# A change to a kernel

A Trainium2 kernel in raw Bass. Each change is traced through the code before it is run; then its result is given, and at the end why.

## The inputs

From the reference program:

~~~python
D_MODEL = 1024
BATCH = 1
SEQ = 512
DEPTH = 2
DEC_BATCH = 8
DEC_SEQ = 8
PAST_LEN = 2048
PAGE_SIZE = 128
N_EVEN = (DEPTH + 1) // 2
N_ODD = DEPTH // 2
EPS = 1e-6
CHUNK = 128
A_W = D_MODEL // 2
A_G = 4
A_C = A_W // A_G
B_W = D_MODEL // 2
HB = 8
NB = B_W // HB
W_LORA = 64
A_LORA = 64
G_LORA = 128
P_B = 3 * B_W + W_LORA + A_LORA + G_LORA
GN_EPS = 64e-5
C_W = D_MODEL // 2
NBLK = 8
BW = C_W // NBLK
CONV_W = 4
LRU_C = 8.0
H_D = 8
HD = 64
N_KV = 2
H_I = 8
D_I = 32
TOPK_MAX = 256
Q_BLOCK = 128
P_D = H_D * HD + 2 * N_KV * HD + H_I * D_I + D_I + H_I
ROPE_THETA = 500000.0
P_EVEN = 2 * A_W + P_B
P_ODD = 2 * C_W + P_D
MEM = 256
XH = 4
XHD = D_MODEL // XH
D_FF = ((8 * D_MODEL // 3 + 255) // 256) * 256
kernel_name = 'hybrid_gmlp_rwkv7_rglru_dsa_decode_step'
~~~

The reference program's inputs, by name, type and shape:

~~~text
x_prompt: float32 [1, 512, 1024]
x_sample: float32 [8, 8, 1024]
mem_prompt: float32 [1, 256, 1024]
state_rwkv: float32 [1, 8, 8, 64, 64]
state_rwkv_shift: float32 [1, 8, 1792]
state_lru_h: float32 [1, 8, 512]
state_lru_conv: float32 [1, 8, 3, 512]
cache_attn_k: float32 [1, 160, 128, 2, 64]
cache_attn_v: float32 [1, 160, 128, 2, 64]
cache_attn_kidx: float32 [1, 160, 128, 32]
cache_mem_k: float32 [2, 8, 256, 4, 256]
cache_mem_v: float32 [2, 8, 256, 4, 256]
page_table: int32 [8, 16]
norm_mix: float32 [2, 1024]
norm_x: float32 [2, 1024]
norm_mem: float32 [2, 1024]
norm_ffn: float32 [2, 1024]
norm_final: float32 [1024]
w_xq: float32 [2, 1024, 1024]
w_xk: float32 [2, 1024, 1024]
w_xv: float32 [2, 1024, 1024]
w_xo: float32 [2, 1024, 1024]
w_ff_gate: float32 [2, 1024, 2816]
w_ff_up: float32 [2, 1024, 2816]
w_ff_down: float32 [2, 2816, 1024]
e_w_in: float32 [1, 1024, 2816]
e_w_out: float32 [1, 1024, 1024]
a_ln_g: float32 [1, 512]
a_ln_b: float32 [1, 512]
a_ws: float32 [1, 4, 128, 128]
a_bs: float32 [1, 4, 128]
b_mu: float32 [1, 1792]
b_w0: float32 [1, 512]
b_wB: float32 [1, 64, 512]
b_a0: float32 [1, 512]
b_aB: float32 [1, 64, 512]
b_gB: float32 [1, 128, 512]
b_kk: float32 [1, 512]
b_ka: float32 [1, 512]
b_rk: float32 [1, 8, 64]
b_gn_g: float32 [1, 512]
b_gn_b: float32 [1, 512]
o_w_in: float32 [1, 1024, 2088]
o_w_out: float32 [1, 1024, 1024]
c_conv_w: float32 [1, 4, 512]
c_conv_b: float32 [1, 512]
c_wx: float32 [1, 8, 64, 64]
c_bx: float32 [1, 512]
c_wa: float32 [1, 8, 64, 64]
c_ba: float32 [1, 512]
c_lambda: float32 [1, 512]
~~~

## The kernel

This version passes the check below. Parts that the changes do not touch are left out, as marked.

~~~python
from contextlib import ExitStack
import numpy as np
import concourse.bass as bass
from concourse import mybir
ALU = mybir.AluOpType
ACT = mybir.ActivationFunctionType
F32 = mybir.dt.float32
I32 = mybir.dt.int32
F32R = mybir.dt.float32r
AX_X = mybir.AxisListType.X
ds = bass.ds
P = 128
D = 1024
KT = D // P
TP, NS, LS = 512, 8, 8
TS = NS * LS
T = TP + TS
# ... lines 18 to 21 left out
MEM = 256
XH, XHD = 4, 256
DFF = 2816
FT = DFF // P
# ... lines 26 to 32 left out
SLOTS = 4
SLOT = 1408
# ... lines 35 to 39 left out
EW_T, OW_T = 22, 17
# ... lines 41 to 104 left out
def rotary(head, theta=500000.0):
    rot = head // 4
    half = rot // 2
# ... lines 108 to 132 left out
        self.base, self.per, self.k = self.n, per, 0
# ... lines 134 to 137 left out
class Gemm:
    blocks = 0
    outs = 0
    def __init__(self, src, n_out, kt, per_out=1):
        self.src, self.n_out, self.kt, self.per_out = src, n_out, kt, per_out
        self.g0, self.o0 = Gemm.blocks, Gemm.outs
        self.n = n_out * per_out
        Gemm.blocks += self.n
        Gemm.outs += n_out
        self.g1, self.o1 = Gemm.blocks, Gemm.outs
    def steps(self):
        at, left = 0, self.n
        if self.g0 == 0:
            yield 0, SLOTS, 1
            at, left = SLOTS, left - SLOTS
        if left // SLOTS:
            yield at, SLOTS, left // SLOTS
        at += left // SLOTS * SLOTS
        if left % SLOTS:
            yield at, left % SLOTS, 1
def build(nc, a, out):
    Gemm.blocks = Gemm.outs = 0
    ctx = ExitStack()
    sems = {}
    def S(name):
        if name not in sems:
            sems[name] = ctx.enter_context(nc.semaphore(name))
        return sems[name]
    with ctx:
# ... lines 167 to 169 left out
        with nc.sbuf_tensor("PJ", [P, EW_T * T], F32) as PJt:
            pass
        HGH = ctx.enter_context(nc.sbuf_tensor("hidden_high", [P, FT * T], F32R))[:, :].rearrange("p (k t) -> p k t", k=FT)
        PJ = PJt[:, :].rearrange("p (k t) -> p k t", k=EW_T)
        with ExitStack() as other_stages:
            def for_other_stages(name, width):
                return other_stages.enter_context(nc.sbuf_tensor(name, [P, width], F32))
            PMt = for_other_stages("PM", 14 * T)
# ... lines 178 to 182 left out
        PM = PMt[:, :].rearrange("p (k t) -> p k t", k=14)
        H = Ht[:, :].rearrange("p (k t) -> p k t", k=KT)
        ring = sb("ring", SLOTS * SLOT)[:, :].rearrange("p (s n) -> p s n", s=SLOTS)
        par = sb("par", NPAR)
        ones = sb("ones", P)
        eps = sb("eps", 4)
        PT = ctx.enter_context(nc.sbuf_tensor("PT", [1, NS * NPG], I32))
        with nc.sbuf_tensor("SC", [P, 13720], F32) as SC:
            pass
        SPt = ctx.enter_context(nc.sbuf_tensor("split", [P, 2 * KT * T + 4 * D], F32R))
        HH = SPt[:, 0:KT * T].rearrange("p (k t) -> p k t", k=KT)
        HL = SPt[:, KT * T:2 * KT * T].rearrange("p (k t) -> p k t", k=KT)
        DW = FT // 2 * P
        DWH, DWL = (SPt[:, 2 * DW * x:2 * DW * (x + 1)].rearrange("p (s n) -> p s n", s=2) for x in range(2))
        WH, WL = (SPt[:, 2 * KT * T + 2 * D * x:2 * KT * T + 2 * D * (x + 1)].rearrange("p (s n) -> p s n", s=2) for x in range(2))
        ps = ctx.enter_context(nc.psum_tensor("ps", [P, 8, 512], F32))
# ... lines 199 to 201 left out
        def G(name, k=0):
            o, _ = PCOL[name]
            return par[:, o + k:o + k + 1]
        def two(ap):
            return ap.rearrange("p (a b) -> p a b", a=2)
        def pair(b):
            return ps[:, b:b + 2, 0:HT]
# ... lines 209 to 224 stand in the diff
            g.s0, g.h0 = blocks_split, tiles_split
# ... lines 226 to 231 stand in the diff
            for at, k, reps in g.steps():
                def body(it):
                    for j in range(k):
                        b = g.g0 + at + j
                        if b >= SLOTS or reps > 1:
                            sp.wait_ge(S("block_done"), it * SLOTS + (b - SLOTS + 1))
                        sp.dma_start(ring[:, b % SLOTS, 0:w], src[it * SLOTS + (at + j)]).then_inc(S(f"slot{b % SLOTS}"), 16)
                if reps == 1:
                    body(0)
                else:
                    with sp.Fori(0, reps) as it:
                        body(it)
        def product(pe, g, rhs, norm=None):
            for at, k, reps in g.steps():
                def body(it):
                    for j in range(k):
                        b = g.g0 + at + j
# ... lines 249 to 251 left out
                        pe.wait_ge(S(f"slot{b % SLOTS}"), it * 16 + 16 * (b // SLOTS + 1))
                        if sub == 0 and (o >= 2 or reps > 1):
                            pe.wait_ge(S("out_taken"), it * outs + (o - 1))
                        for kt in range(g.kt):
                            if norm is not None and at == 0 and j == 0:
                                pe.wait_ge(S("normed"), KT * norm + kt + 1)
# ... lines 258 to 262 left out
                        mm.then_inc(S("block_done"), 1)
# ... lines 264 to 268 left out
        def take(dve, g, dst, add):
            for at, k, reps in g.steps():
                def body(it):
                    for j in range(k):
# ... lines 273 to 276 left out
                        bank = 2 * ((g.o0 + o) % 2)
                        dve.wait_ge(S("block_done"), it * SLOTS + (b + 1))
                        d = dst[:, ds(it * (SLOTS // g.per_out) + o, 1), :].rearrange("p o (a b) -> p (o a) b", a=2)
                        if add:
                            nc.vector.tensor_tensor(d, pair(bank), d, ALU.add).then_inc(S("out_taken"), 1)
                        else:
                            nc.vector.tensor_copy(d, pair(bank)).then_inc(S("out_taken"), 1)
# ... lines 284 to 300 left out
        def split_product(pe, g, free=None):
            def body(it, c):
# ... lines 303 to 306 left out
                elif o >= 2:
                    pe.wait_ge(S("out_taken"), it * 4 + (o - 1))
                for kt in range(KT):
                    if c == 0:
                        pe.wait_ge(S("h_low"), g.h0 + kt + 1)
# ... lines 312 to 316 left out
                mm.then_inc(S("block_done"), 1)
            rounds(pe, g, body)
        def high(act, g, it, c):
            b = g.g0 + c
            act.wait_ge(S(f"slot{b % SLOTS}"), it * 16 + 16 * (b // SLOTS + 1))
            if b >= 2:
                act.wait_ge(S("block_done"), it * 4 + (b - 1))
            nc.scalar.activation(g.w_parts[0][:, c % 2, :], ring[:, b % SLOTS, 0:g.kt * P], ACT.Copy).then_inc(S("w_high"), 1)
# ... lines 325 to 329 left out
        def split_high(act, g, ready=None, step=None, after=None):
            for c in range(2):
                high(act, g, 0, c)
            for k in range(KT):
                if ready:
                    ready(k)
                nc.scalar.activation(HH[:, k, :], H[:, k, :], ACT.Copy).then_inc(S("h_high"), 1)
            def body(it, c):
                act.wait_ge(S("block_done"), it * 4 + (g.g0 + c + 1))
# ... lines 339 to 353 left out
        def split_take(dve, g, dst=None, add=False, step=None, after=None):
            def take_one(it, c):
                bank = 2 * ((g.o0 + c) % 2)
                dve.wait_ge(S("block_done"), it * 4 + (g.g0 + c + 1))
                d = dst[:, ds(it * 4 + c, 1), :].rearrange("p o (a b) -> p (o a) b", a=2)
                if add:
                    nc.vector.tensor_tensor(d, pair(bank), d, ALU.add).then_inc(S("out_taken"), 1)
                else:
                    nc.vector.tensor_copy(d, pair(bank)).then_inc(S("out_taken"), 1)
# ... lines 363 to 374 left out
        def norm_act(act, n, x_ready):
            x_ready(act)
            for k in range(0, KT, 2):
                nc.scalar.activation(SQ[:, k, :], X[:, k, :], ACT.Square).then_inc(S("square_even"), 1)
            act.wait_ge(S("norm_sum"), n + 1)
            nc.scalar.activation(two(RMS), pair(4), ACT.Sqrt, bias=eps[:, 0:1], scale=1.0 / D).then_inc(S("norm_root"), 1)
# ... lines 381 to 387 left out
        def norm_dve(dve, n, x_ready, gain, link, g=None):
# ... lines 389 to 403 left out
        def taken(g):
            return lambda eng: eng.wait_ge(S("out_taken"), g.o1)
# ... lines 406 to 416 left out
        def a_act(act):
# ... lines 418 to 421 left out
            nc.scalar.activation(two(A_MU), pair(6), ACT.Sqrt, bias=eps[:, 0:1], scale=1.0 / AW).then_inc(S("a_root"), 1)
        def column_sums(pe, src, bank, lhsT, n=4):
# ... lines 424 to 428 left out
        def a_pe(pe):
            pe.wait_ge(S("a_gelu"), 1)
            column_sums(pe, A_V, 4, ones[:, :]).then_inc(S("a_products"), 1)
            pe.wait_ge(S("a_squares"), 1)
            column_sums(pe, A_SQ, 6, ones[:, :]).then_inc(S("a_products"), 1)
# ... lines 434 to 504 left out
        def b_pre_dve(dve, link):
# ... lines 506 to 532 left out
            for k in range(4):
                nc.vector.tensor_scalar(KI[:, k, :], K[:, k, :], G("k_k", k), None, ALU.mult).then_inc(S("b_kk"), 1)
# ... lines 535 to 553 left out
        def b_pre_act(act):
# ... lines 555 to 560 left out
            for k in range(4):
                nc.scalar.activation(two(KD[:, k, :]), pair(2 * k), ACT.Sigmoid, bias=G("w0", k)).then_inc(S("b_sig"), 1)
            act.wait_ge(S("b_products"), 2)
            for k in range(4):
                nc.scalar.activation(two(BI[:, k, :]), pair(2 * k), ACT.Sigmoid, bias=G("a0", k)).then_inc(S("b_sig"), 1)
# ... lines 566 to 570 left out
            nc.scalar.activation(RD, LC, ACT.Exp, scale=-1.0).then_inc(S("b_decay"), 1)
# ... lines 572 to 594 left out
                    mm = nc.tensor.matmul(ps[:, 2 * k + h, 0:HT], C("heads"), src[:, k, h * HT:(h + 1) * HT],
                                          start=True, stop=True)
# ... lines 597 to 605 left out
        def mm4(bank, lhsT, rhs, start=True, stop=True):
# ... lines 607 to 674 left out
        def chunk_act(act, n, levels, sample):
            act.wait_ge(S("c_turned"), n + 1)
            nc.scalar.activation(TM.rearrange("p x q n -> p x (q n)"), ps[:, 0:4, :], ACT.Copy).then_inc(S("c_tm"), 1)
            for l in range(1, levels):
                for s, qs in enumerate(STREAMS):
                    act.wait_ge(S("c_ymm"), 2 * (5 * n + l) + (s - 1))
                    nc.scalar.activation(Yb[:, qs], stream(3 * s, s), ACT.Copy).then_inc(S("c_y"), 1)
            act.wait_ge(S("c_w1mm"), n + 1)
            nc.scalar.activation(W1, banks(6), ACT.Copy).then_inc(S("c_w1"), 1)
# ... lines 684 to 686 left out
            nc.scalar.activation(KD[:, :, ds(n * 64, 64)], ps[:, 5, 0:256].rearrange("p (q t) -> p q t", q=4),
                                 ACT.Copy).then_inc(S("c_yout"), 1)
# ... lines 689 to 693 left out
        def spread_x(x, n, k):
            spread(XB[:, x], (KD, BI, KI, V)[x][:, :, ds(n * 64 + 64 * k, 64)]).then_inc(S("c_spread"), 1)
        def chunk_rest(n, k):
            nc.vector.tensor_copy(RDc, RD[:, :, ds(n * 64 + 64 * k, 64)]).then_inc(S("c_spread"), 1)
# ... lines 698 to 757 left out
        READ = [(W1b, Sbb), (Ub2, Vb2)]
        WRITE = [(Ub2, Vb2), (W1b, Sbb)]
        def sample_state_dve(dve, link):
            def operands(b, i):
# ... lines 762 to 765 left out
                spread(st, S0[:, ds(b + i, 1), :, :].rearrange("p o q n -> p (o q) n")).then_inc(S("s_operands"), 1)
# ... lines 767 to 801 left out
        def b_post_dve(dve, link):
# ... lines 803 to 811 left out
            for k in range(4):
                nc.vector.scalar_tensor_tensor(LC[:, k, :], R[:, k, :], G("r_k", k), K[:, k, :], ALU.mult, ALU.mult)\
# ... lines 814 to 817 left out
            nc.vector.tensor_tensor(RD, RD, GT, ALU.mult).then_inc(S("b_out"), 1)
# ... lines 819 to 826 left out
            head_sums(LC).then_inc(S("b_products"), 1)
        def b_post_act(act):
            act.wait_ge(S("b_products"), 6)
# ... lines 830 to 838 stand in the diff
        SKt, SVt = PJt[:, 8 * T:8 * T + 4096], PMt[:, 0:4096]
        SKs = [SKt[:, 2048 * i:2048 * (i + 1)].rearrange("p (k m) -> p k m", k=KT) for i in range(2)]
        SVs = [SVt[:, 2048 * i:2048 * (i + 1)].rearrange("p (j n) -> p j n", j=2) for i in range(2)]
        XP = PMt[:, 4096:5120].rearrange("p (i m) -> p i m", i=4)
        XPT = PMt[:, 5120:6144].rearrange("p (j q) -> p j q", j=2)
        XQS = PMt[:, 6144:7168].rearrange("p (d q) -> p d q", d=2)
        XVS = PMt[:, 7168:7680].rearrange("p (j n) -> p j n", j=2)
        XST = PMt[:, 7680:7700]
        YQZ = [SC[:, 10752 + 256 * i:10752 + 256 * (i + 1)].rearrange("p (k c) -> p k c", k=KT) for i in range(2)]
        YP = [SC[0:32, 11264 + 256 * i:11264 + 256 * (i + 1)] for i in range(2)]
        YPT = [SC[:, 11776 + 64 * i:11776 + 64 * (i + 1)].rearrange("p (j c) -> p j c", j=2) for i in range(2)]
        YST = SC[0:32, 11904:11912]
# ... lines 851 to 869 stand in the diff
                def body(it):
                    for j in range(k):
                        b = g.g0 + at + j
                        o = g.o0 + at + j
                        pe.wait_ge(S(f"slot{b % SLOTS}"), it * 16 + 16 * (b // SLOTS + 1))
                        pe.wait_ge(S("out_taken"), it * SLOTS + (o - 1))
                        bank = ps[:, 2 * (o % 2), 0:MEM]
                        for half in range(1 if keys else 2):
                            for kt in range(KT):
                                w = ring[:, b % SLOTS, kt * P:(kt + 1) * P]
                                if keys:
                                    mm = nc.tensor.matmul(bank, w, MN[:, kt, :], start=(kt == 0), stop=(kt == KT - 1))
                                else:
                                    mm = nc.tensor.matmul(bank[:, half * P:(half + 1) * P], MN[:, kt, half * P:(half + 1) * P],
                                                          w, start=(kt == 0), stop=(kt == KT - 1))
                        mm.then_inc(S("block_done"), 1)
                assert k == SLOTS
                with pe.Fori(0, reps) as it:
                    body(it)
        def memory_take(dve, g, keys):
            for at, k, reps in g.steps():
                with dve.Fori(0, reps) as it:
                    for j in range(k):
                        b = g.g0 + at + j
                        dve.wait_ge(S("block_done"), it * SLOTS + (b + 1))
                        bank = ps[:, 2 * ((g.o0 + at + j) % 2), 0:MEM]
                        if keys:
                            d = MK[:, ds(it * SLOTS + (at + j), 1), :].rearrange("p o m -> p (o m)")
                            nc.vector.tensor_copy(d, bank).then_inc(S("out_taken"), 1)
                        else:
                            d = MV[:, :, ds(it * (SLOTS * P) + (at + j) * P, P)]
                            nc.vector.tensor_copy(d, bank.rearrange("p (j n) -> p j n", j=2)).then_inc(S("out_taken"), 1)
        def cross_pool(pool, l):
            taken([G_EOUT, G_OOUT][l])(pool)
            for i in range(2):
# ... lines 905 to 910 stand in the diff
                nc.gpsimd.tensor_copy(XQS, XQ[:, ds(h * 2, 2), 0:TP]).then_inc(S("x_q"), 1)
                for i in range(2):
                    pool.wait_ge(S("y_logits"), h * 2 + max(8 * l + i - 1, 0) + CREDIT)
                    for hh in range(XH):
                        q = XQ[:, 2 * hh:2 * hh + 2, ds(h * (2 * LS) + (TP + i * LS), LS)]
                        nc.gpsimd.tensor_copy(YQZ[i][:, 2 * hh:2 * hh + 2, LS * hh:LS * hh + LS], q).then_inc(S("y_q"), 1)
                pool.wait_ge(S("x_outmm"), n + CREDIT)
                nc.gpsimd.tensor_copy(XVS, MV[:, :, ds(h * XHD, XHD)]).then_inc(S("x_v"), 1)
        def cross_pe(pe, l):
            def x_logits(h, k):
# ... lines 921 to 923 left out
                for i in range(4):
                    for d in range(2):
                        mm = nc.tensor.matmul(ps[:, i // 2, (i % 2) * MEM:(i % 2 + 1) * MEM], XQS[:, d, i * P:(i + 1) * P],
# ... lines 927 to 939 left out
            def turn(h, last):
# ... lines 941 to 966 left out
                for i in range(2):
                    pe.wait_ge(S(f"sv{i}"), h * 16 + 16 * (4 * l + 1))
                    for d in range(KT):
                        for j in range(2):
                            mm = nc.tensor.matmul(ps[:, 7 - i, 256 + d * LS:256 + (d + 1) * LS],
                                                  SVs[i][:, j, d * P:(d + 1) * P],
                                                  YPT[i][:, j, (d // 2) * LS:(d // 2 + 1) * LS],
# ... lines 974 to 979 stand in the diff
            turn(XH - 1, True)
        def cross_dve(dve, l, link):
# ... lines 982 to 986 left out
            def y_maxima(h, i):
                m = h * 2 + (8 * l + i)
                dve.wait_ge(S("y_logits"), m + 1 + CREDIT)
                link(nc.vector.tensor_reduce(YST[:, 4 * i:4 * i + 1], ps[0:32, 6, 0:MEM], AX_X, ALU.max))
                nc.vector.tensor_scalar(YST[:, 4 * i + 1:4 * i + 2], YST[:, 4 * i:4 * i + 1], -XSC, None, ALU.mult)\
                  .then_inc(S("y_bias"), 1)
            def turn(h, last):
# ... lines 994 to 1013 left out
                for i in range(2):
# ... lines 1015 to 1017 left out
                    nc.vector.tensor_copy(H[:, :, ds(h * (2 * LS) + (TP + i * LS), LS)], o).then_inc(S("y_out"), 1)
# ... lines 1019 to 1024 left out
        def cross_act(act, l):
            def x_exp(h, k):
# ... lines 1027 to 1029 left out
                for i in range(4):
                    nc.scalar.activation(XP[:, i, :], ps[:, i // 2, (i % 2) * MEM:(i % 2 + 1) * MEM], ACT.Exp,
                                         bias=XST[:, 4 + i:5 + i], scale=XSC, accum_out=XST[:, 8 + i:9 + i])\
# ... lines 1033 to 1054 left out
        def gate_act(act, l):
            g, d = LD[l]["gu"], LD[l]["d"]
            def silu(it, c):
                if c % 2 == 0:
                    act.wait_ge(S("h_low"), it * 2 + (d.h0 + c // 2 - 1))
                    nc.scalar.activation(two(SGt[:, c // 2 % 2, :]), pair(2 * ((g.o0 + c) % 2)), ACT.Silu).then_inc(S("silu"), 1)
            def high_part(it, c):
                if c % 2:
                    act.wait_ge(S("out_taken"), it * 4 + (g.o0 + c + 1))
                    nc.scalar.activation(hidden(HGH, it, c), SGt[:, c // 2 % 2, :], ACT.Copy).then_inc(S("h_high"), 1)
            split_high(act, g, normed_tiles(act, 2 + 3 * l), silu, high_part)
        def gate_dve(dve, l):
            g, d = LD[l]["gu"], LD[l]["d"]
            def times_up(it, c):
                if c % 2:
                    dve.wait_ge(S("silu"), it * 2 + (FT * l + c // 2 + 1) + CREDIT)
                    dve.wait_ge(S("block_done"), it * 4 + (g.g0 + c + 1))
                    gate = two(SGt[:, c // 2 % 2, :])
                    nc.vector.tensor_tensor(gate, pair(2 * ((g.o0 + c) % 2)), gate, ALU.mult).then_inc(S("out_taken"), 2)
# ... lines 1074 to 1079 left out
        def down_pe(pe, l):
            g = LD[l]["d"]
            pe.wait_ge(S("h_low"), g.h0 + FT)
            def body(it, c):
                o, sub = g.o0 + c // 2, c % 2
                pe.wait_ge(S("w_low"), it * 4 + (g.s0 + c + 1))
                if sub == 0:
                    pe.wait_ge(S("out_taken"), it * 2 + (o - 1))
# ... lines 1088 to 1093 left out
                mm.then_inc(S("block_done"), 1)
            rounds(pe, g, body)
        def down_act(act, l):
            g = LD[l]["d"]
            act.wait_ge(S("block_done"), g.g0)
# ... lines 1099 to 1104 left out
        def down_dve(dve, l):
# ... lines 1106 to 1108 left out
            def body(it, c):
                if c % 2:
                    dve.wait_ge(S("block_done"), it * 4 + (g.g0 + c + 1))
                    d = X[:, ds(it * 2 + c // 2, 1), :].rearrange("p o (a b) -> p (o a) b", a=2)
                    nc.vector.tensor_tensor(d, pair(2 * ((g.o0 + c // 2) % 2)), d, ALU.add).then_inc(S("out_taken"), 1)
# ... lines 1114 to 1116 left out
        def gate_free(pe, g, l):
            def free(it, c):
                if c % 2 == 0:
                    pe.wait_ge(S("silu"), it * 2 + (FT * l + c // 2) + CREDIT)
                else:
                    pe.wait_ge(S("out_taken"), it * 4 + (g.o0 + c - 1))
# ... lines 1123 to 1133 left out
        def c_dve(dve, link):
# ... lines 1135 to 1187 left out
            nc.vector.tensor_tensor(H[:, 0:4, :], XC, GP, ALU.mult).then_inc(S("l_out"), 1)
        def c_act(act):
            taken(G_OIN)(act)
            act.wait_ge(S("l_logs"), 1)
            nc.scalar.activation(LU, LU, ACT.Exp, scale=-1.0).then_inc(S("l_exp"), 1)
            for x, (dst, bias) in enumerate(((GX, "bx"), (GA, "ba"))):
                act.wait_ge(S("l_gates"), x + 1)
                for k in range(4):
                    nc.scalar.activation(two(dst[:, k, :]), pair(2 * k), ACT.Sigmoid, bias=G(bias, k)).then_inc(S("l_sig"), 1)
            act.wait_ge(S("l_logs"), 2)
            act.wait_ge(S("l_sig"), 8)
            for k in range(4):
                nc.scalar.activation(CA[:, k, :], GA[:, k, :], ACT.Exp, scale=LS8[:, k:k + 1]).then_inc(S("l_decay"), 1)
            act.wait_ge(S("l_decay"), 4)
            for k in range(4):
                nc.scalar.activation(GA[:, k, :], GA[:, k, :], ACT.Tanh, scale=LS8[:, k:k + 1]).then_inc(S("l_decay"), 1)
            act.wait_ge(S("d_rot"), 1)
            nc.scalar.activation(flat(RT), all_banks, ACT.Copy).then_inc(S("q_roped"), 1)
            act.wait_ge(S("l_logs"), 3)
            nc.scalar.activation(GA, GA, ACT.Sqrt).then_inc(S("l_decay"), 1)
# ... lines 1208 to 1311 left out
        def d_score_pe(pe):
            pe.wait_ge(S("d_ready"), 6)
# ... lines 1314 to 1354 left out
        def d_prompt_pool(pool):
            pool.wait_ge(S("d_ready"), 6)
            with pool.Fori(0, 4) as g:
                pool.wait_ge(S("p_logits"), g * 4 + CREDIT)
                nc.gpsimd.tensor_copy(QG, Q1[:, ds(g, 1), 0:TP].rearrange("p o t -> p (o t)")).then_inc(S("p_q"), 1)
        def d_prompt_pe(pe):
            def logits(g, i):
                w = (i + 1) * P
                if i == 0:
                    pe.wait_ge(S("p_q"), g + 1)
                pe.wait_ge(S("p_masked"), g * 4 + i + CREDIT)
                for v in range(2):
# ... lines 1367 to 1378 stand in the diff
                        for j in range(i + 1):
                            mm = nc.tensor.transpose(ps[:, 2 + v, j * P:(j + 1) * P], ZP[:, v, j * P:(j + 1) * P], C("ident"))
                    mm.then_inc(S("p_turned"), 1)
                    pe.wait_ge(S("p_pt"), g * 4 + (i + 1) + CREDIT)
                    pe.wait_ge(S("p_out"), g * 4 + i + CREDIT)
                    for v in range(2):
                        for j in range(i + 1):
                            mm = nc.tensor.matmul(ps[64 * v:64 * v + 64, 4, 0:P], VT[:, j, 64 * v:64 * v + 64],
                                                  PTP[:, v, j * P:(j + 1) * P], start=(j == 0), stop=(j == i))
                    mm.then_inc(S("p_outmm"), 1)
# ... lines 1389 to 1397 stand in the diff
                dve.wait_ge(S("top"), r + (3 * (TOPK_P // 8) + 1))
                nc.vector.memset(T8[:, 24:25], 0.0)
# ... lines 1400 to 1402 left out
            with dve.Fori(0, 4) as g:
                link.enter(g, 4 * 2)
                for i in range(4):
# ... lines 1406 to 1415 left out
                    link(nc.vector.reciprocal(DST[:, 6:8], DST[:, 4:6]))
# ... lines 1417 to 1420 left out
                    dst = H[:, ds(g + 4, 1), i * P:w].rearrange("p o t -> p (o t)")
                    nc.vector.tensor_copy(dst, ps[:, 4, 0:P]).then_inc(S("p_out"), 1)
            link.leave(4)
# ... lines 1424 to 1439 stand in the diff
            def page(b, i, g):
                return sp.value_load(PT[0:1, ds(b * NPG + (i * NPG + g), 1)], min_val=0, max_val=a["pool_ki"].shape[0] - 1)
            def ki(b, i, again):
                if again:
                    sp.wait_ge(S("t_chunk"), b * 5 + (5 * i - 5))
                for g in range(NPG):
                    sp.dma_start(KS[i][0:32, g * PAGE:(g + 1) * PAGE],
                                 a["pool_ki"][ds(page(b, i, g), 1)].rearrange("o d n -> (o d) n")).then_inc(S(f"pages{i}"), 16)
            def kv(b, i, again):
                if again:
                    sp.wait_ge(S("u_logits"), b + (i - 1) + CREDIT)
                numbers = [page(b, i, g) for g in range(NPG)]
                for g, pg in enumerate(numbers):
                    sp.dma_start(KS[i][:, g * PAGE:(g + 1) * PAGE], a["pool_k"][ds(pg, 1)].rearrange("o d n -> (o d) n"))\
                      .then_inc(S(f"pages{i}"), 16)
                if again:
                    sp.wait_ge(S("u_outmm"), b + (i - 1) + CREDIT)
                for g, pg in enumerate(numbers):
                    sp.dma_start(VS[i][:, g, :], a["pool_v"][ds(pg, 1)].rearrange("o n d -> (o n) d")).then_inc(S(f"pv{i}"), 16)
            for i in range(2):
                ki(0, i, False)
            with sp.Fori(1, NS // 2) as b2:
                b = b2 * 2
                for i in range(2):
                    ki(b, i, True)
# ... lines 1465 to 1470 stand in the diff
                    kv(b, i, True)
        def d_index_pool(pool):
            nc.gpsimd.memset(WSs, 0.0).then_inc(S("zeroed"), 1)
            pool.wait_ge(S("zeroed"), 3)
            with pool.Fori(0, NS) as b:
                pool.wait_ge(S("t_sum"), b * 5 + CREDIT)
                nc.gpsimd.tensor_copy(QIb.rearrange("p (h t) -> p h t", h=8), QIS[:, ds(b, 1)].rearrange("p o h t -> p (o h) t"))\
                  .then_inc(S("t_copy"), 1)
                nc.gpsimd.tensor_copy(KNb, KR[0:32, ds(b * LS + TP, LS)]).then_inc(S("t_copy"), 1)
                nc.gpsimd.tensor_copy(WSs[:, 0:TS], WSB[:, ds(b, 1), :].rearrange("p o t -> p (o t)")).then_inc(S("t_copy"), 1)
# ... lines 1481 to 1525 left out
        def d_index_dve(dve, link):
            dve.wait_ge(S("t_sum"), 5 * NS + CREDIT)
            nc.vector.tensor_copy(SS[:, 0:PAST].rearrange("p (c n) -> p c n", c=4), ps[0:TS, 2:6, :]).then_inc(S("d_ready"), 1)
            nc.vector.tensor_tensor(SS[:, PAST:LK], ps[0:TS, 6, 0:LS], C("causal_n")[0:TS], ALU.add).then_inc(S("d_ready"), 1)
            dve.wait_ge(S("d_ready"), 8)
        def d_sample_pool(pool):
            nc.gpsimd.memset(QB, 0.0).then_inc(S("zeroed"), 1)
            pool.wait_ge(S("zeroed"), 4)
            with pool.Fori(0, NS) as b:
                pool.wait_ge(S("u_logits"), b + CREDIT)
                for v in range(2):
                    r = slice(64 * v, 64 * v + 64)
                    nc.gpsimd.tensor_copy(QB[r, 32 * v:32 * v + 32].rearrange("p (g t) -> p g t", g=4),
                                          Q1[r, :, ds(b * LS + TP, LS)]).then_inc(S("u_copy"), 1)
                nc.gpsimd.tensor_copy(MRb, C("mask_rows")[0:TS, ds(b * 64, 64)]).then_inc(S("u_copy"), 1)
                pool.wait_ge(S("u_outmm"), b + CREDIT)
                nc.gpsimd.tensor_copy(VNb, VN[:, ds(b, 1), :].rearrange("p o d -> p (o d)")).then_inc(S("u_copy"), 1)
# ... lines 1543 to 1578 left out
        def d_sample_dve(dve, link):
# ... lines 1580 to 1587 left out
            def rest(b, last):
# ... lines 1589 to 1598 left out
                for v in range(2):
                    r = slice(64 * v, 64 * v + 64)
                    nc.vector.tensor_copy(H[r, 4:8, ds(b * LS + TP, LS)],
                                          ps[r, 7, 64 + 32 * v:96 + 32 * v].rearrange("p (g t) -> p g t", g=4)).then_inc(S("u_out"), 1)
            maxima(0, 0)
            with dve.Fori(0, NS - 1) as b:
# ... lines 1605 to 1608 left out
        def d_sample_act(act):
            with act.Fori(0, NS) as b:
                act.wait_ge(S("u_bias"), b + 1)
                act.wait_ge(S("u_turned"), b + CREDIT)
                nc.scalar.activation(ZS[:, 0:PAST].rearrange("p (c n) -> p c n", c=4), ps[0:TS, 0:4, :], ACT.Exp,
# ... lines 1614 to 1620 stand in the diff
        block = ctx.enter_context(nc.Block())
        def normed(eng, n):
            eng.wait_ge(S("normed"), KT * (n + 1))
        @block.sync
        def _(sp):
            sp.dma_start(X, a["x"]).then_inc(S("x_in"), 16)
            sp.dma_start(par[:, :], a["par"]).then_inc(S("par_in"), 16)
            weights_in(sp, G_EIN)
            weights_in(sp, G_EOUT)
            def cache_in(l):
                taken([G_EOUT, G_OOUT][l])(sp)
                normed(sp, 1 + 3 * l)
                for i in range(2):
                    sp.dma_start(SKs[i], a["mk"][NS * l + i]).then_inc(S(f"sk{i}"), 16)
                    sp.dma_start(SVs[i], a["mv"][NS * l + i]).then_inc(S(f"sv{i}"), 16)
                for h in range(1, XH):
                    for i in range(2):
                        sp.wait_ge(S("y_logits"), h * 2 + (8 * l + i - 1) + CREDIT)
                        sp.dma_start(SKs[i], a["mk"][h * 2 + (NS * l + i)]).then_inc(S(f"sk{i}"), 16)
                    for i in range(2):
                        sp.wait_ge(S("y_outmm"), h * 2 + (8 * l + i - 1))
                        sp.dma_start(SVs[i], a["mv"][h * 2 + (NS * l + i)]).then_inc(S(f"sv{i}"), 16)
            for l in range(2):
                if l == 1:
# ... lines 1645 to 1651 stand in the diff
                    weights_in(sp, LD[l][k])
        @block.gpsimd
        def _(pool):
            nc.gpsimd.memset(ones[:, :], 1.0).then_inc(S("consts_set"), 1)
            for name in CREDITED:
                pool.sem_inc(S(name), CREDIT)
            for j, v in enumerate((EPS, GN_EPS, 1e-12)):
                nc.gpsimd.memset(eps[:, j:j + 1], v).then_inc(S("consts_set"), 1)
            pool.dma_start(cst[:, :], a["cst"]).then_inc(S("cst_in"), 16)
            taken(G_EIN)(pool)
# ... lines 1662 to 1670 left out
            with pool.Fori(0, NRC) as n:
# ... lines 1672 to 1676 left out
            pool.dma_start(out["rs"], S0).then_inc(S("b_stored"), 16)
            for hh in range(2):
                r = slice(64 * hh, 64 * hh + 64)
# ... lines 1680 to 1694 stand in the diff
                pool.wait_ge(S("cst_in"), 32)
                for dst, name in ((WXA, "wxa"), (LH0, "lh0"), (LCV, "lcv")):
                    pool.dma_start(dst, a[name]).then_inc(S("lru_in"), 16)
                pool.dma_start(ROT, a["rot"]).then_inc(S("rotary_in"), 16)
                pool.wait_ge(S("l_conv_out"), 1 + NS)
                pool.dma_start(out["conv"], CO).then_inc(S("c_stored"), 16)
                pool.dma_start(out["v"], V1).then_inc(S("d_stored"), 16)
# ... lines 1702 to 1707 stand in the diff
                d_index_pool(pool)
                d_prompt_pool(pool)
                d_sample_pool(pool)
                pool.wait_ge(S("c_stored"), 32)
                pool.wait_ge(S("d_stored"), 48)
# ... lines 1713 to 1718 left out
        def _(pe):
            pe.wait_ge(S("consts_set"), 4)
            norm_pe(pe, 0)
            split_product(pe, G_EIN)
# ... lines 1723 to 1727 left out
            with pe.Fori(0, NRC) as n:
# ... lines 1729 to 1732 left out
            split_product(pe, G_EOUT)
            for l in range(2):
                if l == 1:
                    norm_pe(pe, 3)
                    split_product(pe, G_OIN)
                    c_pe(pe)
# ... lines 1739 to 1753 stand in the diff
                norm_pe(pe, 2 + 3 * l)
                split_product(pe, LD[l]["gu"], gate_free(pe, LD[l]["gu"], l))
                down_pe(pe, l)
            norm_pe(pe, 6)
        @block.scalar
        def _(act):
# ... lines 1760 to 1762 left out
            split_high(act, G_EIN, normed_tiles(act, 0))
            a_act(act)
            b_pre_act(act)
            with act.Fori(0, NRC) as n:
# ... lines 1767 to 1771 left out
            act.wait_ge(S("b_out"), 1)
            split_high(act, G_EOUT)
            for l in range(2):
                if l == 1:
                    norm_act(act, 3, RES[3])
# ... lines 1777 to 1792 stand in the diff
                norm_act(act, 2 + 3 * l, RES[2 + 3 * l])
                gate_act(act, l)
                down_act(act, l)
            norm_act(act, 6, RES[6])
        @block.vector
        def _(dve):
            link = Chain(dve, S("vector_chain"))
            dve.wait_ge(S("par_in"), 16)
            norm_dve(dve, 0, RES[0], GAINS[0], link, G_EIN)
            split_take(dve, G_EIN, PJ)
# ... lines 1803 to 1809 left out
            with dve.Fori(0, NRC) as n:
# ... lines 1811 to 1816 left out
            split_low(dve, G_EOUT)
            split_take(dve, G_EOUT, X, True)
            for l in range(2):
                if l == 1:
                    norm_dve(dve, 3, RES[3], GAINS[3], link, G_OIN)
                    split_take(dve, G_OIN, PJ)
                    c_dve(dve, link)
# ... lines 1824 to 1838 stand in the diff
                split_take(dve, LD[l]["o"], X, True)
                norm_dve(dve, 2 + 3 * l, RES[2 + 3 * l], GAINS[2 + 3 * l], link, LD[l]["gu"])
                gate_dve(dve, l)
# ... lines 1842 to 1846 left out
def blocks_of(w, kt):
    k, n = w.shape
    b = w.reshape(k // (kt * P), kt, P, n // P, P).transpose(3, 0, 2, 1, 4)
    return np.ascontiguousarray(b).reshape(-1, P, kt * P)
B_COLS = np.concatenate([np.arange(0, 512), np.arange(576, 1600), np.arange(512, 576), np.arange(1600, 1792)])
HEADS = np.concatenate([np.r_[64 * j:64 * j + 64, 64 * (4 + j):64 * (4 + j) + 64] for j in range(4)])
def kernel(**i):
# ... lines 1854 to 1860 left out
    n["mem"] = tiles(i["mem_prompt"][0].T)
# ... lines 1862 to 1944 left out
    mk = r["mk"].transpose(0, 3, 2, 1).reshape(2, 1, MEM, XH, XHD)
    mv = r["mv"].transpose(0, 2, 1, 3).reshape(2, 1, MEM, XH, XHD)
# ... lines 1947 to 1951 left out
~~~

## The check

Each version is built for the chip and then run in the instruction-level simulator with its race detector on. The run must end, and the outputs must be finite and agree with the reference within bounds. A version can fail by a data race, a semaphore race, a deadlock, NaN or inf, wrong values, a read of memory that it has not written, or a refusal by the build. The simulator fills memory that was never written with NaN and refuses most reads of bytes that still belong to an earlier tile.

## Change 1, to the kernel above

~~~diff
--- before.py
+++ after.py
@@ -209,16 +209,15 @@
         G_EIN = Gemm("w_ein", EW_T, KT)
         G_EOUT = Gemm("w_eout", KT, KT)
         layers = []
-        G_MIX = [G_EIN, G_EOUT]
-        plan = [G_EIN, G_EOUT]
         for l in range(2):
             if l == 1:
-                G_OIN, G_OOUT = Gemm("w_oin", OW_T, KT), Gemm("w_oout", KT, KT)
-                plan += [G_OIN, G_OOUT]
-            g = dict(k=Gemm(f"w_xk{l}", KT, KT), v=Gemm(f"w_xv{l}", KT, KT), q=Gemm(f"w_xq{l}", KT, KT),
-                     o=Gemm(f"w_xo{l}", KT, KT), gu=Gemm(f"w_gu{l}", 2 * FT, KT), d=Gemm(f"w_d{l}", KT, FT // 2, 2))
+                G_OIN = Gemm("w_oin", OW_T, KT)
+            g = dict(k=Gemm(f"w_xk{l}", KT, KT), v=Gemm(f"w_xv{l}", KT, KT))
+            if l == 1:
+                G_OOUT = Gemm("w_oout", KT, KT)
+            g |= dict(q=Gemm(f"w_xq{l}", KT, KT), o=Gemm(f"w_xo{l}", KT, KT), gu=Gemm(f"w_gu{l}", 2 * FT, KT),
+                      d=Gemm(f"w_d{l}", KT, FT // 2, 2))
             layers.append(g)
-            plan += list(g.values())
         blocks_split = tiles_split = 0
         for g in (G_EIN, G_EOUT, layers[0]["o"], layers[0]["gu"], layers[0]["d"],
                   G_OIN, G_OOUT, layers[1]["o"], layers[1]["gu"], layers[1]["d"]):
@@ -226,6 +225,7 @@
             g.w_parts = (DWH, DWL) if g.per_out == 2 else (WH, WL)
             blocks_split += g.n
             tiles_split += g.kt * g.per_out
+        LD = layers
         def weights_in(sp, g):
             src = a[g.src]
             w = g.kt * P
@@ -830,9 +830,11 @@
             nc.scalar.activation(LC.rearrange("p k (a b) -> p (k a) b", a=2), all_banks, ACT.Sqrt, bias=eps[:, 1:2],
                                  scale=1.0 / 64).then_inc(S("b_root"), 1)
         MR = PMt[:, 10 * T:10 * T + 2048].rearrange("p (k m) -> p k m", k=KT)
-        MSQ = PJt[:, 0:2048].rearrange("p (k m) -> p k m", k=KT)
-        RM, RMI = PJt[:, 2048:2304], PJt[:, 2304:2560]
-        MN = SC[:, 4608:6656].rearrange("p (k m) -> p k m", k=KT)
+        MSQs = [PJt[:, o:o + 2048].rearrange("p (k m) -> p k m", k=KT) for o in (0, 17 * T)]
+        RMs = [(PJt[:, 2048:2304], PJt[:, 2304:2560]), (PMt[:, 4096:4352], PMt[:, 4352:4608])]
+        MST = PMt[:, 4608:5120].rearrange("p (s n) -> p s n", s=2)
+        MNs = [SC[:, 4608:6656].rearrange("p (k m) -> p k m", k=KT), MSQs[1]]
+        MN = MNs[0]
         MK = SC[:, 6656:8704].rearrange("p (k m) -> p k m", k=KT)
         MV = SC[:, 8704:10752].rearrange("p (j n) -> p j n", j=2)
         XQ = PJ[:, 0:8, :]
@@ -851,19 +853,19 @@
         XSC = XHD ** -0.5
         def mem_act(act, l):
             act.wait_ge(S("mem_in"), 16 * (l + 1))
-            nc.scalar.activation(MSQ, MR, ACT.Square).then_inc(S("m_square"), 1)
+            nc.scalar.activation(MSQs[l], MR, ACT.Square).then_inc(S("m_square"), 1)
             act.wait_ge(S("m_sum"), l + 1)
-            nc.scalar.activation(RM, ps[:, 6, 0:MEM], ACT.Sqrt, bias=eps[:, 0:1], scale=1.0 / D).then_inc(S("m_root"), 1)
+            nc.scalar.activation(RMs[l][0], ps[:, 7, 0:MEM], ACT.Sqrt, bias=eps[:, 0:1], scale=1.0 / D).then_inc(S("m_root"), 1)
         def mem_pe(pe, l):
             pe.wait_ge(S("m_square"), l + 1)
             for k in range(KT):
-                mm = nc.tensor.matmul(ps[:, 6, 0:MEM], ones[:, :], MSQ[:, k, :], start=(k == 0), stop=(k == KT - 1))
+                mm = nc.tensor.matmul(ps[:, 7, 0:MEM], ones[:, :], MSQs[l][:, k, :], start=(k == 0), stop=(k == KT - 1))
             mm.then_inc(S("m_sum"), 1)
         def mem_dve(dve, l, link):
             dve.wait_ge(S("m_root"), l + 1)
-            link(nc.vector.reciprocal(RMI, RM))
+            link(nc.vector.reciprocal(RMs[l][1], RMs[l][0]))
             for k in range(KT):
-                nc.vector.scalar_tensor_tensor(MN[:, k, :], MR[:, k, :], G(f"mem{l}", k), RMI, ALU.mult, ALU.mult)\
+                nc.vector.scalar_tensor_tensor(MNs[l][:, k, :], MR[:, k, :], G(f"mem{l}", k), RMs[l][1], ALU.mult, ALU.mult)\
                   .then_inc(S("m_normed"), 1)
         def memory_product(pe, g, keys):
             for at, k, reps in g.steps():
@@ -905,6 +907,8 @@
                 nc.gpsimd.memset(YQZ[i], 0.0).then_inc(S("zeroed"), 1)
             pool.wait_ge(S("zeroed"), 4 * l + 2)
             pool.wait_ge(S("out_taken"), layers[l]["q"].o1)
+            if l == 1:
+                pool.wait_ge(S("mem_in"), 64)
             with pool.Fori(0, XH) as h:
                 n = h + 4 * l
                 pool.wait_ge(S("x_logits"), n + CREDIT)
@@ -974,6 +978,8 @@
                                                   start=(j == 0), stop=(j == 1))
                     mm.then_inc(S("y_outmm"), 1)
             pe.wait_ge(S("out_taken"), layers[l]["q"].o1)
+            if l == 1:
+                pe.wait_ge(S("mem_in"), 64)
             x_logits(0, 0)
             with pe.Fori(0, XH - 1) as h:
                 turn(h, False)
@@ -1367,12 +1373,28 @@
                     r = slice(64 * v, 64 * v + 64)
                     mm = nc.tensor.matmul(ps[:, v, 0:w], QG[r, i * P:w], K1[r, 0:w], start=True, stop=True)
                 mm.then_inc(S("p_logits"), 1)
-            def heads(g, last):
+            def memory_block(g, i, keys):
+                m = LD[1]["k"]
+                b = m.g0 + i
+                pe.wait_ge(S(f"slot{b % SLOTS}"), g * 16 + 16 * (b // SLOTS + 1))
+                pe.wait_ge(S("out_taken"), g * 4 + (m.o0 + i - 1))
+                bank = ps[:, 5 + i % 2, 0:MEM]
+                for half in range(1 if keys else 2):
+                    for kt in range(KT):
+                        w = ring[:, b % SLOTS, kt * P:(kt + 1) * P]
+                        if keys:
+                            mm = nc.tensor.matmul(bank, w, MNs[1][:, kt, :], start=(kt == 0), stop=(kt == KT - 1))
+                        else:
+                            mm = nc.tensor.matmul(bank[:, half * P:(half + 1) * P], MNs[1][:, kt, half * P:(half + 1) * P],
+                                                  w, start=(kt == 0), stop=(kt == KT - 1))
+                mm.then_inc(S("block_done"), 1)
+            def heads(g, keys, last=False):
                 for i in range(4):
                     if i < 3:
                         logits(g, i + 1)
                     elif not last:
                         logits(g + 1, 0)
+                    memory_block(g, i, keys)
                     pe.wait_ge(S("p_normed"), g * 4 + (i + 1))
                     pe.wait_ge(S("p_pt"), g * 4 + i + CREDIT)
                     for v in range(2):
@@ -1389,9 +1411,12 @@
             pe.wait_ge(S("mask"), 3)
             pe.wait_ge(S("d_ready"), 8)
             logits(0, 0)
-            with pe.Fori(0, 3) as g:
-                heads(g, False)
-            heads(3, True)
+            pe.wait_ge(S("m_normed"), 2 * KT)
+            with pe.Fori(0, 2) as g:
+                heads(g, True)
+            heads(2, False)
+            heads(3, False, last=True)
+            pe.wait_ge(S("out_taken"), LD[1]["v"].o1)
         def d_prompt_dve(dve, link):
             def round(r):
                 nc.vector.max(T8[0:TS, 0:8], SS).then_inc(S("top"), 1)
@@ -1424,16 +1449,32 @@
             link(nc.vector.tensor_scalar(SS, SS, TAKEN, BIG, ALU.is_equal, ALU.mult))
             nc.vector.tensor_scalar(SS, SS, -BIG, None, ALU.add).then_inc(S("mask"), 1)
         def d_prompt_act(act):
-            with act.Fori(0, 4) as g:
+            m = LD[1]["k"]
+            def heads(g, keys):
                 for i in range(4):
                     w = (i + 1) * P
                     act.wait_ge(S("p_bias"), g * 4 + (i + 1))
                     for v in range(2):
                         nc.scalar.activation(ZP[:, v, 0:w], ZP[:, v, 0:w], ACT.Exp, bias=DST[:, 2 + v:3 + v],
                                              accum_out=DST[:, 4 + v:5 + v]).then_inc(S("p_exp"), 1)
+                    act.wait_ge(S("block_done"), g * 4 + (m.g0 + i + 1))
+                    nc.scalar.activation(MST[:, i % 2, :], ps[:, 5 + i % 2, 0:MEM], ACT.Copy).then_inc(S("out_taken"), 1)
+                    act.wait_ge(S("out_taken"), g * 4 + (m.o0 + i + 1))
+                    if keys:
+                        act.dma_start(out["mk"][1][:, ds(g * 4 + i, 1), :].rearrange("p o m -> p (o m)"), MST[:, i % 2, :])\
+                          .then_inc(S("m1_stored"), 16)
+                    else:
+                        n = (4 * (g - 2) + i) * P
+                        act.dma_start(out["mv"][1][:, :, n:n + P], MST[:, i % 2, :].rearrange("p (j n) -> p j n", j=2))\
+                          .then_inc(S("m1_stored"), 16)
                     act.wait_ge(S("p_turned"), g * 4 + (i + 1) + CREDIT)
                     act.wait_ge(S("p_outmm"), g * 4 + i + CREDIT)
                     nc.scalar.activation(PTP[:, :, 0:w], ps[:, 2:4, 0:w], ACT.Copy).then_inc(S("p_pt"), 1)
+                    act.wait_ge(S("m1_stored"), g * 64 + (16 * i + 16))
+            with act.Fori(0, 2) as g:
+                heads(g, True)
+            for g in (2, 3):
+                heads(g, False)
         def pages_in(sp):
             sp.wait_ge(S("l_out"), 1)
             sp.wait_ge(S("b_in"), 80)
@@ -1465,6 +1506,8 @@
             sp.wait_ge(S("t_chunk"), 5 * NS)
             for i in range(2):
                 kv(0, i, False)
+            for g in (LD[1]["k"], LD[1]["v"]):
+                weights_in(sp, g)
             with sp.Fori(1, NS // 2) as b2:
                 b = b2 * 2
                 for i in range(2):
@@ -1614,7 +1657,6 @@
                                      bias=DST[0:TS, 3:4], scale=0.125, accum_out=DST[0:TS, 4:5]).then_inc(S("u_exp"), 1)
                 nc.scalar.activation(ZS[:, PAST:LK], ps[0:TS, 4, 0:LS], ACT.Exp, bias=DST[0:TS, 3:4], scale=0.125,
                                      accum_out=DST[0:TS, 5:6]).then_inc(S("u_exp"), 1)
-        LD = layers
         RES = [lambda e: e.wait_ge(S("x_in"), 16), taken(G_EOUT), taken(LD[0]["o"]), taken(LD[0]["d"]), taken(G_OOUT),
                taken(LD[1]["o"]), taken(LD[1]["d"])]
         GAINS = ["mix0", "x0", "ffn0", "mix1", "x1", "ffn1", "final"]
@@ -1645,7 +1687,7 @@
                     weights_in(sp, G_OIN)
                     pages_in(sp)
                     weights_in(sp, G_OOUT)
-                for k in ("k", "v", "q"):
+                for k in ("q",) if l else ("k", "v", "q"):
                     weights_in(sp, LD[l][k])
                 cache_in(l)
                 for k in ("o", "gu", "d"):
@@ -1680,15 +1722,19 @@
                 pool.dma_start(out["rp"][hh], Sb[r, :, r]).then_inc(S("b_stored"), 16)
             pool.wait_ge(S("b_stored"), 64)
             for l in range(2):
-                if l == 0:
-                    pool.wait_ge(S("b_out"), 1)
+                if l == 1:
+                    taken(G_OOUT)(pool)
+                    pool.wait_ge(S("m1_stored"), 16 * 2 * KT)
+                    pool.dma_start(MK, out["mk"][1]).then_inc(S("mem_in"), 16)
+                    pool.dma_start(MV, out["mv"][1]).then_inc(S("mem_in"), 16)
+                    cross_pool(pool, l)
+                    break
+                pool.wait_ge(S("b_out"), 1)
                 pool.dma_start(MR, a["mem"]).then_inc(S("mem_in"), 16)
                 cross_pool(pool, l)
                 pool.dma_start(out["mk"][l], MK).then_inc(S("m_stored"), 16)
                 pool.dma_start(out["mv"][l], MV).then_inc(S("m_stored"), 16)
-                pool.wait_ge(S("m_stored"), 32 * (l + 1))
-                if l == 1:
-                    break
+                pool.wait_ge(S("m_stored"), 32)
                 taken(LD[0]["d"])(pool)
                 pool.dma_start(cst[:, :], a["cst"]).then_inc(S("cst_in"), 16)
                 taken(G_OIN)(pool)
@@ -1702,6 +1748,8 @@
                 d_rope_pool(pool)
                 pool.wait_ge(S("l_h_out"), 2)
                 pool.dma_start(out["h"], HO).then_inc(S("c_stored"), 16)
+                pool.wait_ge(S("l_out"), 1)
+                pool.dma_start(MR, a["mem"]).then_inc(S("mem_in"), 16)
                 pool.wait_ge(S("d_ready"), 6)
                 pool.dma_start(out["k"], K1).then_inc(S("d_stored"), 16)
                 pool.dma_start(out["ki"], KR[0:32]).then_inc(S("d_stored"), 16)
@@ -1739,15 +1787,18 @@
                     pe.wait_ge(S("cst_in"), 32)
                     d_rope_pe(pe)
                     d_score_pe(pe)
+                    mem_pe(pe, 1)
                     d_index_pe(pe)
                     d_prompt_pe(pe)
                     d_sample_pe(pe)
                     split_product(pe, G_OOUT)
-                mem_pe(pe, l)
+                if l == 0:
+                    mem_pe(pe, 0)
                 norm_pe(pe, 1 + 3 * l)
-                pe.wait_ge(S("m_normed"), KT * (l + 1))
-                memory_product(pe, LD[l]["k"], True)
-                memory_product(pe, LD[l]["v"], False)
+                if l == 0:
+                    pe.wait_ge(S("m_normed"), KT)
+                    memory_product(pe, LD[0]["k"], True)
+                    memory_product(pe, LD[0]["v"], False)
                 product(pe, LD[l]["q"], H, norm=1 + 3 * l)
                 cross_pe(pe, l)
                 split_product(pe, LD[l]["o"])
@@ -1777,16 +1828,19 @@
                     split_high(act, G_OIN, normed_tiles(act, 3))
                     c_act(act)
                     d_score_act(act)
+                    act.wait_ge(S("d_ready"), 6)
+                    mem_act(act, 1)
                     d_index_act(act)
                     d_prompt_act(act)
                     d_sample_act(act)
                     act.wait_ge(S("p_out"), 16 + CREDIT)
                     act.wait_ge(S("u_out"), 2 * NS + CREDIT)
                     split_high(act, G_OOUT)
-                mem_act(act, l)
+                if l == 0:
+                    mem_act(act, 0)
                 norm_act(act, 1 + 3 * l, RES[1 + 3 * l])
                 cross_act(act, l)
-                act.wait_ge(S("m_stored"), 32 * (l + 1))
+                act.wait_ge(S("m_stored"), 32)
                 act.wait_ge(S("x_out"), 8 * (l + 1) + CREDIT)
                 act.wait_ge(S("y_out"), NS * (l + 1) + CREDIT)
                 split_high(act, LD[l]["o"])
@@ -1824,15 +1878,18 @@
                     dve.wait_ge(S("cst_in"), 32)
                     d_rope_dve(dve, link)
                     d_score_dve(dve, link)
+                    mem_dve(dve, 1, link)
                     d_index_dve(dve, link)
                     d_prompt_dve(dve, link)
                     d_sample_dve(dve, link)
                     split_low(dve, G_OOUT)
                     split_take(dve, G_OOUT, X, True)
-                mem_dve(dve, l, link)
+                if l == 0:
+                    mem_dve(dve, 0, link)
                 norm_dve(dve, 1 + 3 * l, RES[1 + 3 * l], GAINS[1 + 3 * l], link)
-                memory_take(dve, LD[l]["k"], True)
-                memory_take(dve, LD[l]["v"], False)
+                if l == 0:
+                    memory_take(dve, LD[0]["k"], True)
+                    memory_take(dve, LD[0]["v"], False)
                 take(dve, LD[l]["q"], XQ, False)
                 cross_dve(dve, l, link)
                 split_low(dve, LD[l]["o"])
~~~

### Trace

1. Hunks in order.
   - Gemm order becomes EIN, EOUT, k0, v0, q0, o0, gu0, d0, OIN, k1, v1, OOUT, q1 and so on. `G_MIX` and `plan` go, and `LD` moves up.
   - Second MSQ/RM/MN buffers: PJ from 17T, and PM 4096..4608. `MST` is PM 4608..5120.
   - `mem_*` use indexed buffers and bank 7 instead of 6.
   - `cross_pool` and `cross_pe` wait `mem_in` 64 for l=1.
   - `d_prompt_pe` gains `memory_block` (banks 5, 6; slots, `out_taken`, `block_done`).
   - `d_prompt_act` copies each block to MST, increments `out_taken` and stores to `out["mk"][1]` or `out["mv"][1]` with `m1_stored`.
   - `pages_in` streams k1 and v1. The sync loop drops them.
   - Pool loads MR early and reloads MK and MV from DRAM. `m_stored` stays at 32.
   - PE, ACT and DVE place mem(1) after d_score and restrict the old memory products to l=0.

2. Numbering. Blocks: EIN 0, EOUT 22, k0 30, v0 38, q0 46, o0 54, gu0 62, d0 106, OIN 122, k1 139, v1 147, OOUT 155, q1 163. Outputs: d0 starts at 106 (8 outputs), OIN 114, k1 131, v1 139, OOUT 147, q1 155. Execution on PE is OIN, k1, v1, OOUT, q1, the same order. Sync is OIN, then k1 and v1 inside `pages_in`, then OOUT, q1. The s0/h0 loop skips k and v, so the split counters keep their order.

3. Slots. Block 139 is in slot 3. PE waits 16*(34+1)=560, and slot 3 has been loaded for blocks 3, 7, ..., 139, which is 35 loads. For g=1 the wait is 576, block 143. For g=2 it is 592, block 147 = v1.g0. The last is g=3, i=3: b=142, slot 2, 3*16+16*36=624; block 154 in slot 2 is the 39th load, 624. The values match.

4. Can sync deadlock? `weights_in` k1 first waits `block_done` 136, which OIN supplies (139 in all). The last block, 154, waits 1*4+(150-4+1)=151, which needs PE to finish block 150, at g=2, i=3. PE reaches that without any page beyond `kv(0, i, False)`. All ki pages precede `sp.wait_ge(S("t_chunk"), 5 * NS)`. Later kv pages serve `d_sample_pe`, which follows the prompt. No cycle.

5. PE against ACT in the prompt. PE at (g,i) issues `memory_block` before its `p_normed` wait; ACT waits `block_done` g*4+(139+i+1) after its exps. First trip: PE waits `out_taken` 130 and increments to 140; ACT waits 140, copies bank 5, and `out_taken` becomes 132. At i=2 PE waits 132, so bank 5 has been read. Middle, g=1, i=0: PE waits 4+130=134, i.e. three of four outputs taken, and the copy of (0,2) is the third. Last, g=3, i=3: PE waits 12+133=145, output 14 of 16 taken, bank 6 free. Does ACT's later `p_turned` wait block it? PE continues from `memory_block` to the transposes with only `p_normed` and the previous `p_pt`; both come from work already released.

6. Two incrementers of `out_taken`. DVE gives up to 131. ACT passed `taken(G_OIN)(act)` at the head of `c_act`, so its first increment follows 131. ACT gives 132..147. DVE's next increment is in OOUT, after `block_done` 156, which PE reaches only after `pe.wait_ge(S("out_taken"), LD[1]["v"].o1)` = 147. No wait can be met by the wrong engine's increment.

7. Banks. Prompt logits use 0 and 1, transposes 2 and 3, outputs 4. Index sums in 2..6 are read by `d_index_dve`, whose increments bring `d_ready` to 8; PE waits 8 before `heads`. Banks 5 and 6 are free. Each v block writes two disjoint column groups, each with its own start and stop; by the Trainium skill's PSUM page a first matmul clears bits and not data, so the finished half survives. At the end ACT has drained both banks.

8. Bank 7 for mem(1). PE writes it after `m_square`, ACT reads it for the Sqrt, and `d_index_pe` follows on PE without a printed wait for `m_root`. Would index work write bank 7? The printed consumer reads banks 2..6; the body of `d_index_pe` and the last reads of d_score are left out. For l=0, products use 0..3 and the norm 4, 5; the cross uses of bank 7 follow the `m_normed` chain.

9. MST. ACT waits `out_taken` up to its own copy (131+i+1) before the DMA, so the copy has completed. At the end of each i it waits g*64+16*i+16, thus only one store is in flight: 16, 32, ..., 256. The DMA page's warning about two in-flight DMAs on one semaphore does not bite. mv offset: n=(4*(g-2)+i)*128, ending at 1024 for g=3, i=3. mk tiles g*4+i run 0..7. The v block's [P,256] viewed as (j n) has j = half, matching PE's columns.

10. DRAM read-back. Pool waits `m1_stored` 16*2*8=256, exactly the total, so the stores have landed. `mem_in`: MR 16, MR 32, MK and MV to 64. ACT's 32 is full before the last two are issued. PE reads MK and pool reads MV only after 64. Pool's `taken(G_OOUT)` puts the MK and MV writes after the prompt and sample work.

11. Do the reloads overlap norm 4's working buffers? MK and MV are SC 6656..10752. SQ and RMS definitions are left out, so their addresses are unseen. In layer 0 MN at 4608 already lives across norm 1, and YQZ from 10752 is cleared beside the norm; neither covers 6656..10752. No printed line shows an overlap.

12. MSQ/MN sharing. ACT writes PJ 9792..11840, inside 12672 columns. PE reads it, `m_sum`, `m_root`, then DVE overwrites it as MN through `scalar_tensor_tensor`. PE waits `m_normed` 16 before block 139. OIN fills only 17 tiles of PJ, so the start 17T is above them. MR is PM 5760..7808, clear of RM (to 4608) and MST (to 5120). Pool waits `l_out` 1 before loading MR, past the gating that ends `c_dve`. Page and prompt buffer addresses are left out.

13. Removed waits. `m_stored` reaches 32 only, and both printed waits ask 32. The l=1 stores are covered by the 256 wait. `zeroed`: 2, then 3, 4, then 6 = 4*1+2. OOUT: the high part waits `block_done` 154 then 155; PE has 155 after v1. `out_taken` for OOUT starts at 146 and for q1 at 154, both met.

14. Operands: an F32 ACT copy from PSUM to SBUF is legal; ACT DMAs go SBUF to DRAM without a cast; pool DMAs go DRAM to SBUF. `heads(2, ...)` with Python integers gives plain counts.

15. Weighing: every printed counter balances. The riskiest new access is the pair of memory banks 5 and 6 inside the prompt, closed by the `d_ready` 8 wait and the `out_taken` waits. What remains is buffer lifetime in unseen lines: bank 7 beside the index stage, and PJ 17T and PM 4096.. during attention. The forecast is a pass.

Verdict before the run: it passes the check (chance of passing: 77 in 100).

### Result

The version failed with a data race.

~~~text
RaceCondition: Single-core race (core 0)
WRITE(PJ) without proper synchronization with prior op READ(PJ) that updates d_stored to 32, but this WRITE only waited on d_stored >= 16. Both are SDMA packets (numbered per (queue, engine) ring, over the whole run, in the order their producers registered them): prior is packets on SWDGE queue 0 (qPoolDynamic) engines 0,1,2,3,4,5,6,7,8,9,10,11,12,13,14,15 (#27 on engine 0); current is packets on HWDGE queue of SP (qSPDynamicHW) engines 0,1,2,3,4,5,6,7,8,9,10,11,12,13,14,15 (#575 on engine 0): different DMA queues, and nothing but a waited semaphore orders packets across queues. Remedy: wait t [cut]
Prior Instruction I-3340 :  PL DMACopy wait:S[d_ready]>=6 out=[dt.float32@out_k_set:[[576, 128], [1, 576]]] in=[dt.float32@PJ_set+6912:[[12672, 128], [1, 576]]] queue=qPoolDynamic mode=Copy oob_is_err=True cce_op=AluOpType.bypass single_packet=False ant_dge_precooked=False  update:S[d_stored]+=16
Current Instruction I-2982 :  SP DMACopy out=[dt.float32@PJ_set+6656:[[12672, 128], [1, 2048]]] in=[dt.float32@in_mk_set+2359296:[[2048, 128], [1, 2048]]] queue=qSPDynamicHW mode=Copy oob_is_err=True cce_op=AluOpType.bypass single_packet=False ant_dge_precooked=True  update:S[sk1]+=16
~~~

## Trying a fix

The prior read is pool's `out["k"]` store from `K1`, PJ 6912..7488, the second `d_stored` increment, to 32; the remedy text is cut. The current write is `cache_in(1)` loading `SKs[1]`, PJ 4608+2048=6656 to 8704, which covers it. The write knows only `d_stored` 16, the `out["v"]` store. Before the change, pool waited `c_stored` 32 and `d_stored` 48, then loaded MR; `mem_in` passed that on through `mem_act` and `mem_dve` to norm 4, whose `normed` SP awaits. Moving the MR load ahead of the store and mem(1) into attention cut this chain. The repair must put both totals before `normed` 40. DVE, just before norm 4, is the place: it also guards the q take into PJ and the SV loads, where only SP's wait would not guard the take.

~~~diff
--- before.py
+++ after.py
@@ -1887,4 +1887,7 @@
                 if l == 0:
                     mem_dve(dve, 0, link)
+                else:
+                    dve.wait_ge(S("c_stored"), 32)
+                    dve.wait_ge(S("d_stored"), 48)
                 norm_dve(dve, 1 + 3 * l, RES[1 + 3 * l], GAINS[1 + 3 * l], link)
                 if l == 0:
~~~

DVE cannot finish norm 4 before all five stores have landed, so both SK loads follow the K1 read. Pool issues these stores before its own identical waits and needs nothing from norm 4, so no cycle appears. The counts are the final printed totals. No memory is added. The remaining risk is a later race in the second cross stage, around the SV loads or the MK and MV reloads, whose neighbours are partly left out. Chance of passing: 80 in 100.

The patched version passed the check.

The pass confirms that ordering the K1 store before SP's cache loads cures this fault; the patched version was not run on a chip. The patch adds more order than the message asks for: DVE's part of norm 4 now waits for every `d_stored` transfer. A `d_stored` 48 wait in `cache_in`, for layer 1, is a narrower place; so "must put both totals before `normed` 40" is too strong for this message. The buffers of the two `c_stored` stores are defined in left-out lines. That "the q take into PJ" and "the SV loads" need guarding is a guess at left-out lines: `XQ` covers PJ 0..4608, below K1.

## Why change 1 failed

The Trainium skill's DMA page gives the rule: the issuing engine waits on the first DMA's full completion semaphore before it issues the dependent DMA. Before the change the K1 bytes were protected indirectly, because Pool issued the layer-1 MR load after its store waits and norm 4 depended on that load; the change moved the load ahead of those waits. The patch restores a real completion wait on that path. A chip has the same hazard: a late store could send cache bytes to `out["k"]`. No run shows how likely that is; much work separates the two.

The trace in hindsight. Step 13's counts hold, but it stopped short. Headed "Removed waits", it followed `m_stored` and `zeroed` and never asked what the old position of the MR load had ordered. Step 10 noted the new `mem_in` counts, but not that `mem_in` used to carry `d_stored` 48 through ACT into `normed`. No step visited `cache_in`, whose lines the diff does not touch, though its protection passed through lines that the diff moves.

Step 12 checked PJ only for the new MSQ tiles. Step 15's "every printed counter balances" was no argument, since the fault is a missing edge, not a wrong count. Its list of what remains names bank 7, PJ 17T and PM 4096, not the cache tiles in PJ, and its forecast of a pass was false.

K1's definition is left out, but `2 * C_W` followed by `H_D * HD` in the input widths suggests that the key projection is PJ tile 12, inside `SKs[1]`. With the printed `SKt` and the moved load, that was enough to raise the suspicion; the message then gives the address.

To carry over. When an instruction that signals other engines is moved ahead of a store-completion wait on its issuing engine, list every engine that learned of that store only through that signal, directly or by a chain of semaphores, and check each later overwrite of the bytes that the store reads, including those in functions the diff leaves alone.
